# A change to a kernel

A Trainium2 kernel in raw Bass. Each change is traced through the code before it is run; then its result is given, and at the end why.

## The inputs

From the reference program:

~~~python
D_MODEL = 1024
BATCH = 1
SEQ = 512
DEPTH = 1
HEAD_DIM = 64
NSA_HEADS = 8
NSA_KV = 2
SWA_HEADS = 8
SWA_KV = 1
CMP_STRIDE = 16
CMP_LEN = 2 * CMP_STRIDE
CMP_HIDDEN = 256
SEL_LEN = 64
SEL_TOPN = 16
SEL_LOCAL = 2
NSA_WINDOW = 512
SWA_WINDOW = 128
Q_BLOCK = 128
D_FF = 2816
ROPE_THETA = 10000.0
RMS_EPS = 1e-6
FFN_HALF = 0.5
NEG_INF = -1e30
FORCE = 1e9
NSA_Q_W = NSA_HEADS * HEAD_DIM
NSA_KV_W = NSA_KV * HEAD_DIM
NSA_GATE_W = 3 * NSA_HEADS
SWA_Q_W = SWA_HEADS * HEAD_DIM
SWA_KV_W = SWA_KV * HEAD_DIM
IN_WIDTHS = (NSA_Q_W, NSA_KV_W, NSA_KV_W, NSA_KV_W, NSA_KV_W, NSA_KV_W, NSA_KV_W, NSA_GATE_W,
             SWA_Q_W, SWA_KV_W, SWA_KV_W, D_MODEL, D_MODEL)
DEPTH_2 = 2
DN_HEADS = 4
DN_DK = 128
DN_DV = 128
DN_QK = DN_HEADS * DN_DK
DN_V = DN_HEADS * DN_DV
DN_CONV = 5
CHUNK = 64
N_DIR = 2
CF_WIDTH = 512
CF_CONV = 31
N_BRANCH = 2
EPS = 1e-6
D_IN = sum(SIZES)
_drawn_inputs = setup_inputs
def setup_inputs(seed=0):
    out = dict(first_inputs(seed))
    for name, value in second_inputs(seed + 1).items():
        if name != "x":
            out[name + "_2"] = value
    return out
def setup_inputs(seed=0):
    import zlib
    import numpy as np
    out = dict(_drawn_inputs(seed))
    spreads = {}
    factors = {'norm_ffn1': 5.194,
     'norm_mix': 8.0,
     'cmp_pe_k': 8.0,
     'cmp_pe_v': 11.509,
     'swa_sinks': 41.733,
     'norm_ffn2': 6.222,
     'cf_conv_b_2': 5.419,
     'cf_ln_w_2': 3.728,
     'cf_ln_b_2': 8.0,
     'gate_b_2': 8.0,
     'dn_norm_w_2': 3.007}
    for name, (base, spread) in spreads.items():
        noise = np.random.default_rng([zlib.crc32(name.encode()), seed]).standard_normal(out[name].shape)
        drawn = base * np.exp(spread * noise) if base else spread * noise
        out[name] = jnp.asarray(drawn.astype(out[name].dtype))
    for name, factor in factors.items():
        out[name] = (out[name] * factor).astype(out[name].dtype)
    return out
~~~

## The kernel

This version passes the check below. Parts that the changes do not touch are left out, as marked.

~~~python
from contextlib import ExitStack, contextmanager
import numpy as np
import concourse.bass as bass
from concourse import mybir
F32 = mybir.dt.float32
F32R = mybir.dt.float32r
I32 = mybir.dt.int32
U8 = mybir.dt.uint8
ALU = mybir.AluOpType
ACT = mybir.ActivationFunctionType
AX = mybir.AxisListType
P = 128
S = 512
NT = S // P
D = 1024
KD = D // P
FF = 2816
NF = FF // P
HD = 64
# ... lines 20 to 22 left out
CMP_N = 31
DN_H = 4
CF_TAPS = 31
CF_PAD = CF_TAPS // 2
QKV_TAPS = 5
QKV_PAD = QKV_TAPS // 2
N_LAYER = 2
# ... lines 30 to 44 left out
LCOLS = {}
# ... lines 46 to 48 left out
    LCOLS[_name] = (_at, _n)
    _at += _n
N_LCOLS = _at
MATS = ["ident", "ones", "rot", "tri_f", "tri_b", "negstrict_f", "negstrict_b"]
LEVELS = [1, 2, 4, 8, 16, 32, 64]
# ... lines 54 to 69 left out
class Counter:
    BIAS = 256
    def __init__(self, nc, sems, steps):
        self.nc, self.sems, self.steps = nc, sems, steps
# ... lines 74 to 77 left out
        self.found = {}
    def inc(self, key, ins, n=1):
        ins.then_inc(self.sems[key], n)
        self.count[key] = self.count[key].add(n)
        return Tok(key, self.count[key])
    def wait(self, eng, *toks):
        for t in toks:
            if t is not None:
                assert t.lin.const >= 0, (t.key, t.lin.const)
                eng.wait_ge(self.sems[t.key], t.lin.value())
    def now(self, *keys):
        return [Tok(k, self.count[k]) for k in keys]
    def mark(self, name, tok):
        start = self.loops[-1][1]
        self.loops[-1][2][name] = (tok.key, tok.lin.const - start[tok.key].const)
    def prev(self, name):
        loop, start, _, reg = self.loops[-1]
        key, off = self.steps.get(loop, {}).get("marks", {}).get(name, ("pe", 0))
        per = self.steps.get(loop, {}).get("per", {}).get(key, 0)
        return Tok(key, start[key].add(off - per).term(reg, per))
    @contextmanager
    def loop(self, name, n):
        per = self.steps.get(name, {}).get("per", {})
        start = dict(self.count)
        if self.loops:
            self.settle()
            start = dict(self.count)
        with self.nc.Fori(0, n) as reg:
            self.count = {k: c.term(reg, per.get(k, 0)) for k, c in start.items()}
            marks = {}
            self.loops.append((name, start, marks, reg))
            yield reg
            self.loops.pop()
# ... lines 111 to 117 stand in the diff
        return (ctx or top).enter_context(nc.sbuf_tensor(name, shape, dt, side=side))
    names = ["pe", "act", "dve", "pool", "whi", "wlo", "used"]
    sems = {k: top.enter_context(nc.semaphore("s_" + k)) for k in names}
    landed = [top.enter_context(nc.semaphore(f"s_landed{i}")) for i in range(RING)]
    s_par = top.enter_context(nc.semaphore("s_par"))
    s_lpar = top.enter_context(nc.semaphore("s_lpar"))
    s_aux = top.enter_context(nc.semaphore("s_aux"))
    s_out = top.enter_context(nc.semaphore("s_out"))
    C = Counter(nc, sems, steps)
# ... lines 127 to 129 left out
    C.settle = lambda: settle_all()
    def PE(ins): return C.inc("pe", ins)
    def A(ins): return C.inc("act", ins)
    def V(ins): return C.inc("dve", ins)
    def G(ins): return C.inc("pool", ins)
    def need(eng, *toks): C.wait(eng, *toks)
# ... lines 136 to 139 left out
    def settle_pe():
        pe.matmul(ps[:, 7, 0:2], mat("ident"), mats[:, 0, 0:2], start=True, stop=True)
    def settle_dve(n):
        V(dve.tensor_copy(epsc[:, 2 + n:3 + n], epsc[:, 0:1]))
    def rendezvous():
        for eng, own in ((pe, "pe"), (act, "act"), (dve, "dve"), (pool, "pool")):
            need(eng, *C.now(*[k for k in ("pe", "act", "dve", "pool", "used")]))
    h = sb("h", [P, KD, S])
    xh = sb("xh", [P, KD, S], F32R)
    xl = sb("xl", [P, KD, S], F32R)
    raw = sb("raw", [P, RING, UNIT])
    whi = sb("whi", [P, RING, UNIT], F32R)
    wlo = sb("wlo", [P, RING, UNIT], F32R)
    cols = sb("cols", [P, N_COLS])
    mats = sb("mats", [P, len(MATS), P])
    lcol = sb("lcol", [P, N_LCOLS])
# ... lines 156 to 161 stand in the diff
    def lcl(name, i=0, n=1):
        return lcol[:, LCOLS[name][0] + i:LCOLS[name][0] + i + n]
    def mat(name):
        return mats[:, MATS.index(name), :]
    for i in range(RING):
# ... lines 167 to 170 left out
    act.dma_start(lcols[:], a["lcols"]).then_inc(s_par, 16)
    c0 = V(dve.memset(epsc[:, 0:1], EPS))
    c0 = V(dve.memset(epsc[:, 1:2], 1.0))
    for eng in (pe, act, dve, pool):
        eng.wait_ge(s_par, 64)
        need(eng, c0)
    def split_unit(unit):
# ... lines 178 to 181 left out
        hi = Tok("whi", unit.add(C.BIAS + 1))
# ... lines 183 to 189 left out
    def stream(tiles):
# ... lines 191 to 194 left out
        for t, (out, hi, lo, first, last, waits) in enumerate(tiles):
# ... lines 196 to 198 left out
            pe.matmul(out, wh[:, 0:m], hi, start=first, stop=False)
            pe.matmul(out, wh[:, 0:m], lo, start=False, stop=False)
            ins = pe.matmul(out, wl[:, 0:m], hi, start=False, stop=last)
        C.count["unit"] = unit.add(1)
        return C.inc("used", ins)
    def stream_x(out, waits=(), ready=None):
# ... lines 205 to 246 stand in the diff
        for k, src in enumerate(srcs):
            t = A(act.copy(hi[:, k, :], src))
            need(dve, t)
            V(dve.tensor_tensor(lo[:, k, :], src, hi[:, k, :].bitcast(F32), ALU.subtract))
    def ffn(name, gain):
        ready = norm_to_x(lambda k: col(gain, k))
        with ExitStack() as mem:
            mid = sb(name + "_mid", [P, NF, S], ctx=mem)
            sil = sb(name + "_sil", [P, 2, S], ctx=mem)
            mh = sb(name + "_mh", [P, 2, S], F32R, ctx=mem)
            ml = sb(name + "_ml", [P, 2, S], F32R, ctx=mem)
            last = None
            with C.loop(name + "_up", NF // 2) as i:
                for s in range(2):
                    g, u = ps[:, 2 * s, :], ps[:, 2 * s + 1, :]
                    free = C.prev(f"mid{s}")
                    tg = stream_x(g, [free], ready if s == 0 else None)
                    need(act, tg, free)
                    ts = A(act.activation(sil[:, s, :], g, ACT.Silu))
                    tu = stream_x(u)
                    need(dve, ts, tu)
                    last = V(dve.tensor_tensor(mid[:, i * 2 + s, :], sil[:, s, :], u, ALU.mult))
                    C.mark(f"mid{s}", last)
            rendezvous()
            def down(f, s, first, last_f, free):
                need(act, free)
                hi = A(act.copy(mh[:, s, :], mid[:, f, :]))
                need(dve, hi)
                lo = V(dve.tensor_tensor(ml[:, s, :], mid[:, f, :], mh[:, s, :].bitcast(F32), ALU.subtract))
                return stream([(ps[:, d, :], mh[:, s, :], ml[:, s, :], first, last_f, [lo] if d == 0 else [])
                               for d in range(KD)])
            down(0, 0, True, False, None)
            down(1, 1, False, False, None)
            with C.loop(name + "_down", (NF - 6) // 4) as i:
                t = []
                for s in range(4):
                    free = C.prev(f"u{s + 2}") if s < 2 else t[s - 2]
                    t.append(down(i * 4 + 2 + s, s % 2, False, False, free))
                    C.mark(f"u{s}", t[-1])
            used = C.count["used"]
            t = [Tok("used", used.add(-1)), Tok("used", used)]
            for s in range(4):
                t.append(down(NF - 4 + s, s % 2, False, s == 3, t[s]))
            done = C.now("used")
            for d in range(KD):
                need(dve, *done)
                V(dve.scalar_tensor_tensor(out=h[:, d, :], in0=ps[:, d, :], scalar=0.5, in1=h[:, d, :],
                                           op0=ALU.mult, op1=ALU.add))
            rendezvous()
# ... lines 296 to 302 left out
    def rope_tables(cosT, sinT, tmp):
# ... lines 304 to 315 left out
        for out, shift in ((sinT, 0.0), (cosT, 0.25)):
# ... lines 317 to 320 left out
            src = tmp[:, 1, :]
            for cc in (c1, c2, c3):
# ... lines 323 to 325 left out
                src = tmp[:, 3, :]
# ... lines 327 to 333 left out
    def mixer():
        ready = norm_to_x(lambda k: col("norm_mix", k))
        mem = ExitStack()
        qall = sb("qall", [P, 8, S], ctx=mem)
        m_att = ExitStack()
        kd = sb("kd", [P, 5, S], ctx=m_att)
        kcc = sb("kcc", [P, 2, 32], ctx=m_att)
        vcc = sb("vcc", [32, 2, HD], ctx=m_att)
        vtok = sb("vtok", [P, NT, 2, P], ctx=m_att)
        vsw = sb("vsw", [P, NT, P], ctx=m_att)
# ... lines 344 to 348 left out
        m_prj = ExitStack()
# ... lines 350 to 361 left out
        act.dma_start(msk[:], a["masks"]).then_inc(s_lpar, 16)
        act.dma_start(w1[:], a["w1"][0]).then_inc(s_lpar, 16)
        act.dma_start(w2k[:], a["w2k"]).then_inc(s_lpar, 16)
        act.dma_start(w2v[:], a["w2v"]).then_inc(s_lpar, 16)
        rope_tables(cosT[:], sinT[:], tmp)
        for eng in (pe, act, dve, pool):
            eng.wait_ge(s_lpar, 64)
# ... lines 369 to 389 left out
        done = []
# ... lines 391 to 426 left out
        for w in range(2):
            if w == 1:
                need(act, *C.now("pe"))
                act.dma_start(w1[:], a["w1"][1]).then_inc(s_lpar, 16)
                pe.wait_ge(s_lpar, 80)
# ... lines 432 to 437 left out
            for m in range(2):
                for lp in range(16):
                    ins = pe.matmul(ps[:, 7, m * 64:m * 64 + 62], w1[:, lp, m * P:(m + 1) * P],
# ... lines 441 to 459 left out
            if w == 0:
                for m in range(2):
                    ins = pe.matmul(ps[:, 6, 0:62], w2k[:, m, :], hid[:, m, 0:62], start=m == 0, stop=m == 1)
# ... lines 463 to 466 left out
                r = PE(pe.matmul(ps[:, 6, 64:126], mat("rot"), xr[:, 0, 0:62], start=True, stop=True))
                need(dve, r)
                for g in range(2):
# ... lines 470 to 474 left out
                    V(dve.tensor_tensor(kcc[:, g, 0:31], tmp[:, 0, o:o + 31], tmp[:, 1, o:o + 31], ALU.add))
            else:
                for g in range(2):
                    for m in range(2):
                        ins = pe.matmul(ps[0:31, 5 - g, 0:HD], hid[:, m, 31 * g:31 * g + 31],
                                        w2v[:, m, :], start=m == 0, stop=m == 1)
                    t = PE(ins)
                    need(act, t)
# ... lines 483 to 498 stand in the diff
        ce = sb("ce", [P, 2, NT, 32], ctx=m_att)
        cst = sb("cst", [P, 3, 2, NT], ctx=m_att)
        qS, kS = rt[:, 0, :], rt[:, 1:3, :]
        kcS = sb("kcS", [P, 32], ctx=m_att)
        vS = sb("vS", [P, NT, 2, HD], ctx=m_att)
        vcS = sb("vcS", [32, HD], ctx=m_att)
        gS = sb("gS", [P, NT, 3, 2], ctx=m_att)
        skS = sb("skS", [P, 2], ctx=m_att)
        st = sb("st", [P, 2, 5, 4], ctx=m_att)
        def heads(branches, qchunk):
            steps_ = [(hh, i) for hh in range(2) for i in range(NT)]
# ... lines 510 to 513 left out
            def score(n):
# ... lines 515 to 520 left out
                for br in range(2 if nsa else 1):
                    ins = pe.matmul(ps[:, 2 * p + br, 0:(j1 - j0) * P], q, kS[b:b + 64, br, j0 * P:j1 * P],
                                    start=True, stop=True)
                scored[n] = PE(ins)
            def softmax(n):
# ... lines 526 to 533 left out
                if nsa:
                    banks = ps[:, 2 * p:2 * p + 2, :]
                    last = banks[:, :, w - P:w]
                    mask = causal.unsqueeze(1).broadcast_to([P, 2, P])
                else:
                    banks = ps[:, 2 * p:2 * p + 1, :]
                    last = banks[:, 0, 0:w]
# ... lines 541 to 543 left out
                mx, nm, sm, rs, wt = (st[:, p, r, :] for r in range(5))
# ... lines 545 to 572 left out
            def turn(n):
# ... lines 574 to 579 left out
                for br in range(2 if nsa else 1):
                    for j in range(j1 - j0):
                        ins = pe.transpose(ps[:, 5 + br, j * P:(j + 1) * P],
# ... lines 583 to 592 left out
            def apply(n):
# ... lines 594 to 602 left out
                for k, (v, w) in enumerate(terms):
                    ins = pe.matmul(out, v, w, start=k == 0, stop=k == len(terms) - 1)
                pved[n] = PE(ins)
            def compressed():
                for hh in range(2):
                    for i in range(NT):
                        ins = pe.matmul(ps[:, 4 + 3 * hh, 32 * i:32 * i + CMP_N], qS[64 * hh:64 * hh + 64, i * P:(i + 1) * P],
# ... lines 610 to 633 left out
                for hh in range(2):
                    for i in range(NT):
                        ins = pe.transpose(ps[0:31, 5 + hh, i * P:(i + 1) * P], ce[:, hh, i, 0:CMP_N], mat("ident"))
# ... lines 637 to 657 left out
        with C.loop("nsa_group", 2) as g:
# ... lines 659 to 665 left out
            with C.loop("nsa_pair", 2) as c:
                rendezvous()
                G(pool.tensor_copy(qS, qall[:, g * 2 + c, :]))
                for dst, br in ((2, 0), (0, 1), (1, 2)):
                    V(dve.tensor_copy(gS[:, :, dst, :], gts_v[:, :, br, bass.ds(g * 4 + c * 2, 2)]))
                rendezvous()
                heads(3, g * 2 + c)
        rendezvous()
        G(pool.tensor_copy(kS[:, 0, :], kd[:, 4, :]))
        V(dve.tensor_copy(vS[:, :, 0, :], vsw[:, :, 0:HD]))
        with C.loop("swa_pair", 4) as c:
            rendezvous()
            G(pool.tensor_copy(qS, qall[:, c + 4, :]))
            V(dve.tensor_copy(skS[:], cols[:, bass.ds(c * 2 + COLS["sinks"][0], 2)]))
            rendezvous()
# ... lines 681 to 690 stand in the diff
        merge("m1", oh, ol, None)
        mem.close()
    def merge(name, fh, fl, gate_b):
        with ExitStack() as mem:
            yh = sb(name + "_yh", [P, KD, S], F32R, mem)
            yl = sb(name + "_yl", [P, KD, S], F32R, mem)
            sg = sb(name + "_sg", [P, 2, 2, S], ctx=mem)
            gb = sb(name + "_gb", [P, 2, 4], ctx=mem)
            ym = rt
            rendezvous()
            with C.loop(name + "_gate", 2) as i:
                if gate_b:
                    for r in range(2):
                        need(dve, *C.now("act"))
                        tb = V(dve.tensor_copy(gb[:, r, :], gate_b(r, i)))
                    need(act, tb)
                done = []
                for s in range(4):
                    p = s % 2
                    free = done[s - 2] if s >= 2 else C.prev(f"y{s + 2}")
                    bank = 4 * p
                    for r in range(2):
                        t = stream_x(ps[:, bank + r, :], [free])
                        need(act, t, free)
                        ts = A(act.activation(sg[:, p, r, :], ps[:, bank + r, :], ACT.Sigmoid,
                                              bias=gb[:, r, s:s + 1] if gate_b else 0.0))
# ... lines 717 to 725 left out
                    t = A(act.copy(yh[:, i * 4 + s, :], ym[:, p, :]))
                    need(dve, t)
                    done.append(V(dve.tensor_tensor(yl[:, i * 4 + s, :], ym[:, p, :],
                                                    yh[:, i * 4 + s, :].bitcast(F32), ALU.subtract)))
                    C.mark(f"y{s}", done[-1])
            rendezvous()
            with C.loop(name + "_out", 2) as i:
                for s in range(4):
                    t = stream([(ps[:, s, :], yh[:, k, :], yl[:, k, :], k == 0, k == KD - 1,
                                 [C.prev(f"h{s}")] if k == 0 else []) for k in range(KD)])
                    need(dve, t)
                    C.mark(f"h{s}", V(dve.tensor_tensor(h[:, i * 4 + s, :], h[:, i * 4 + s, :], ps[:, s, :],
                                                        ALU.add)))
# ... lines 739 to 770 stand in the diff
        o = sb("o", [P, 4, S], ctx=keep)
# ... lines 772 to 792 stand in the diff
                xa, xb = xh[:, k, j * P:(j + 1) * P], xl[:, k, j * P:(j + 1) * P]
                pe.matmul(out, xa, wabh[:, k, :], start=k == 0, stop=False)
# ... lines 795 to 812 stand in the diff
        need(act, ab_done)
        A(act.activation(bt, raw_ab[:, :, 8:16], ACT.Sigmoid))
        t = A(act.activation(v[7][:, 0, :], lcl("a_log", 0, 8), ACT.Exp))
        need(dve, t)
        chain = [
            lambda: V(dve.tensor_tensor(v[0], raw_ab[:, :, 0:8], tok8(lcl("dt_bias", 0, 8)), ALU.add)),
            lambda: V(dve.tensor_scalar(v[1], v[0], -1.0, None, ALU.mult)),
            lambda: V(dve.tensor_tensor(v[1], v[0], v[1], ALU.max)),
            lambda: A(act.activation(v[2], v[1], ACT.Exp, scale=-1.0)),
            lambda: V(dve.tensor_scalar(v[3], v[2], 1.0, None, ALU.add)),
            lambda: V(dve.tensor_scalar(v[4], v[3], -1.0, 1e-30, ALU.add, ALU.add)),
            lambda: V(dve.reciprocal(v[4], v[4])),
# ... lines 825 to 829 left out
            lambda: V(dve.scalar_tensor_tensor(out=gl, in0=v[5], scalar=-1.0, in1=tok8(v[7][:, 0, :]), op0=ALU.mult,
                                               op1=ALU.mult)),
        ]
        for f in chain:
# ... lines 834 to 862 stand in the diff
                t = stream_x(ps[:, s, :], [C.prev(f"cp{s}")])
                need(act, t, conv[s - 2] if s >= 2 else C.prev(f"conv{s + 2}"))
                t = A(act.copy(cp[:, p, QKV_PAD:QKV_PAD + S], ps[:, s, :]))
                C.mark(f"cp{s}", t)
                need(dve, t, outs[s - 2] if s >= 2 else C.prev(f"out{s + 2}"))
                for k in range(QKV_TAPS):
                    w = tap[:, s * QKV_TAPS + k:s * QKV_TAPS + k + 1]
                    if k == 0:
                        t = V(dve.tensor_scalar(acc[:, p, :], cp[:, p, k:k + S], w, None, ALU.mult))
                    else:
# ... lines 873 to 940 stand in the diff
        need(act, *C.now("dve"))
        need(dve, *C.now("dve"))
        fh = sb("fh", [P, 8, S], F32R, wide, side="right")
        fl = sb("fl", [P, 8, S], F32R, wide, side="right")
        split_into(fh, fl, [o[:, c, :] for c in range(4)] + [cu[:, c, :] for c in range(4)])
        rendezvous()
        keep.close()
        merge("m2", fh, fl, lambda r, i: lcol[:, bass.ds(i * 4 + 8 * r + LCOLS["gate_b"][0], 4)])
        wide.close()
    def delta(qkv, gl, bt, o, levels):
        mem = ExitStack()
        bufs = [[sb(f"dl{d}_{n}", [P, DN_H, P], ctx=mem) for n in range(9)] + [
            rt[:, 2 * d + r, :].rearrange("p (h c) -> p h c", h=DN_H) for r in range(2)] for d in range(2)]
        sm = sb("dl_small", [P, 2, 8, DN_H], ctx=mem)
        def direction(d, i):
# ... lines 956 to 964 left out
            def per_head(f):
                for hd in range(DN_H):
                    ins = f(hd)
                return PE(ins)
            tk = G(pool.tensor_copy(KT[:] if d < 2 else KT, k))
            tv = A(act.copy(Y[:], v_))
            V(dve.tensor_copy(gs, gl[:, tile, 4 * d:4 * d + 4]))
            tg = V(dve.tensor_copy(be, bt[:, tile, 4 * d:4 * d + 4]))
# ... lines 973 to 987 left out
            ts = V(dve.tensor_tensor(DT[:], B4[0], heads4(gc), ALU.subtract))
# ... lines 989 to 1020 left out
            tv = A(act.copy(vt[:], B4[1]))
            yield
            ti = V(dve.tensor_copy(T[:], all_heads(mat("ident"))))
# ... lines 1024 to 1083 left out
        with C.loop("chunk", NT) as i:
            rendezvous()
            gens = [direction(0, i), direction(1, i)]
            live = True
            while live:
                live = False
                for g in gens:
                    if next(g, "end") != "end":
# ... lines 1092 to 1135 stand in the diff
        k, n = w.shape
        return w.reshape(k // P, P, n // P, P).transpose(2, 1, 0, 3).reshape(n // P, P, k)
    def down(w):
        return w.reshape(w.shape[0] // P, P, D)
    def pairs(*ws):
        return np.stack(ws, 1).reshape(-1, P, ws[0].shape[-1])
    def ffn(g, u, d):
        return [pairs(proj(g), proj(u)), down(d)]
    units = ffn(x["ffn1_gate"][0], x["ffn1_up"][0], x["ffn1_down"][0])
# ... lines 1145 to 1147 left out
    both = np.concatenate([sv, ng, sv[:, :40]], 1)
    units += [proj(nq), proj(sq), proj(ksl), proj(kwn), proj(np.concatenate([sk, sk], 1)), proj(kc), proj(vc),
              proj(vsl), proj(vwn), proj(both)]
    ab = np.concatenate([proj(x["w_branch_a"][0]), proj(x["w_branch_b"][0])], 2)
    units += [pairs(proj(ga), proj(gb), ab), proj(x["w_out"][0])]
    units += ffn(x["ffn2_gate"][0], x["ffn2_up"][0], x["ffn2_down"][0])
    wab = []
    for l in range(N_LAYER):
        w = x["w_in_2"][l]
        qkv, za, al, bl, val, glu, zb, gt = np.split(w, np.cumsum((1536, 512, 8, 8, 512, 512, 512)), axis=1)
        wab.append(np.concatenate([al, bl], 1).reshape(KD, P, 16).transpose(1, 0, 2))
        g = gt.reshape(D, 2, D)
        out = np.concatenate([proj(x["w_dn_out_2"][l]), proj(x["w_cf_out_2"][l])], 2)
        units += [pairs(proj(glu), proj(val)), proj(za), proj(zb), proj(qkv),
                  pairs(proj(g[:, 0]), proj(g[:, 1]), out), proj(x["w_out_2"][l])]
    stream = np.concatenate(units)
    assert stream.shape == (N_UNITS, P, UNIT), stream.shape
    stream = np.concatenate([stream, stream[:SPARE]])
    def c(v):
        return np.asarray(v).reshape(-1, P).T
    def wide(v):
        return np.broadcast_to(np.asarray(v).reshape(1, -1), (P, np.asarray(v).size))
# ... lines 1170 to 1172 left out
    inv = (np.float32(10000.0) ** (-np.arange(half, dtype=f) / f(half))).astype(f)
    parts = {"norm_ffn1": c(x["norm_ffn1"][0]), "norm_mix": c(x["norm_mix"][0]), "norm_ffn2": c(x["norm_ffn2"][0]),
             "norm_final": c(x["norm_final"]), "final2": c(x["final_norm_w_2"]), "sinks": wide(x["swa_sinks"][0]),
             "pe_k": pe2(x["cmp_pe_k"][0]), "pe_v": pe2(x["cmp_pe_v"][0]), "inv_freq": np.tile(inv, 4).reshape(P, 1)}
    cols = np.concatenate([parts[n] for n in COLS], 1).astype(f)
    lc = []
    for l in range(N_LAYER):
# ... lines 1180 to 1185 left out
        lc.append(np.concatenate([parts[n] for n in LCOLS], 1))
# ... lines 1187 to 1193 left out
    m = {"ident": np.eye(P), "ones": np.ones((P, P)), "rot": rot,
         "tri_f": i[:, None] <= i[None, :], "tri_b": i[:, None] >= i[None, :],
         "negstrict_f": -1.0 * (i[:, None] < i[None, :]), "negstrict_b": -1.0 * (i[:, None] > i[None, :])}
    mats = np.stack([m[n] for n in MATS], 1).astype(f)
    lev = []
    for b in LEVELS:
        blk = i // b
# ... lines 1201 to 1207 stand in the diff
    band = np.where((s - P <= q) & (s > q), 0.0, NEG)
    t = np.arange(S).reshape(NT, P).T[:, :, None]
    n = np.arange(32)[None, None, :]
    vis = np.where((16 * n + 31 <= t) & (n < CMP_N), 0.0, NEG).reshape(P, -1)
    valid = (np.arange(S).reshape(NT, P).T >= 31) * 1.0
    masks = np.concatenate([causal, band, vis, valid], 1).astype(f)
# ... lines 1214 to 1217 left out
    return {"stream": ca(stream), "xT": ca(x["x"][0].T.reshape(KD, P, S).transpose(1, 0, 2)), "cols": ca(cols),
            "lcols": ca(np.stack(lc, 1)), "mats": ca(mats), "levels": ca(levels), "masks": ca(masks),
            "w1": ca(np.stack(w1)), "w2k": ca(w2k), "w2v": ca(w2[1]), "wab": ca(np.stack(wab)),
            "pos": ca(np.tile(x["positions"].reshape(1, S), (P, 1)))}
def kernel(**inputs):
# ... lines 1223 to 1225 left out
    def fresh():
        nc = bacc.Bacc("TRN2", target_bir_lowering=False, num_devices=1)
        a = {n: nc.dram_tensor("in_" + n, v.shape, mybir.dt.from_np(v.dtype), kind="ExternalInput").ap()
             for n, v in arrays.items()}
        a["outT"] = nc.dram_tensor("outT", (P, KD, S), F32, kind="ExternalOutput").ap()
# ... lines 1231 to 1238 stand in the diff
~~~

## The check

Each version is built for the chip and then run in the instruction-level simulator with its race detector on. The run must end, and the outputs must be finite and agree with the reference within bounds. A version can fail by a data race, a semaphore race, a deadlock, NaN or inf, wrong values, a read of memory that it has not written, or a refusal by the build. The simulator fills memory that was never written with NaN and refuses most reads of bytes that still belong to an earlier tile. The race detector takes semaphore waits and drains, with what follows from them, as order. Queue order serves between TensorE's matmuls and transposes, except in the row-tile case below; on another engine it does not order a compute instruction's write after an earlier compute instruction's read, whatever the distance. It also counts as data races, when nothing orders them, two engines on one PSUM bank and 32-partition quadrant, reads included; two matmuls from different row tiles of one tiling mode into one bank and quadrant; and two Pool instructions in which different Q7 cores both read or both write the same 16 partitions, the cores being counted from each operand's start partition. A wait on an engine's compute instruction covers its earlier compute instructions. Most reads of SBUF or PSUM bytes last written under another tensor's name are refused, padding included.

## Change 1, to the kernel above

~~~diff
--- before.py
+++ after.py
@@ -111,7 +111,7 @@
             self.found[name] = {
                 "per": {k: c.const - start[k].const for k, c in self.count.items()}, "marks": marks}
         self.count = {k: c.add(n * per.get(k, 0)) for k, c in start.items()}
-def program(nc, a, steps, stage):
+def program(nc, a, steps):
     pe, act, dve, pool, sp = nc.tensor, nc.scalar, nc.vector, nc.gpsimd, nc.sync
     top = ExitStack()
     def sb(name, shape, dt=F32, ctx=None, side=None):
@@ -156,6 +156,7 @@
     lcols = sb("lcols", [P, N_LAYER, N_LCOLS])
     rt = sb("rt", [P, 4, S])
     epsc = sb("epsc", [P, 6])
+    scl = sb("scl", [P, 8 * NT])
     ps = top.enter_context(nc.psum_tensor("ps", [P, 8, S], F32))
     def col(name, i=0, n=1):
         return cols[:, COLS[name][0] + i:COLS[name][0] + i + n]
@@ -205,42 +206,47 @@
         tiles = [(out, xh[:, k, :], xl[:, k, :], k == 0, k == KD - 1,
                   (list(waits) if k == 0 else []) + ([ready[k]] if ready else [])) for k in range(KD)]
         return stream(tiles)
-    def rms_scale(src, n, total, psb, deps):
-        acc = None
-        sq_done, add_done = [], []
-        for k in range(n):
-            if k >= 2:
-                need(act, add_done[k - 2])
-            need(act, *deps(k))
-            sq_done.append(A(act.activation(rt[:, k % 2, :], src(k), ACT.Square)))
-            need(dve, sq_done[k])
-            if k == 0:
-                acc = V(dve.tensor_copy(rt[:, 2, :], rt[:, 0, :]))
-            else:
-                need(dve, acc)
-                acc = V(dve.tensor_tensor(rt[:, 2, :], rt[:, 2, :], rt[:, k % 2, :], ALU.add))
-            add_done.append(acc)
-        need(pe, acc)
-        t = PE(pe.matmul(psb, mat("ones"), rt[:, 2, :], start=True, stop=True))
-        need(act, t)
-        t = A(act.activation(rt[:, 0, :], psb, ACT.Sqrt, bias=epsc[:, 0:1], scale=1.0 / total))
+    def token_sums(out, squares, first, last):
+        for j in range(NT):
+            ins = pe.matmul(out[:, j:j + 1], squares[:, j * P:(j + 1) * P], mat("ones")[:, 0:1],
+                            start=first and j == 0, stop=last, skip_group_check=True)
+        return PE(ins)
+    def spread(out, colsum):
+        for j in range(NT):
+            ins = pe.matmul(out[:, j * P:(j + 1) * P], colsum[:, j:j + 1].broadcast_to([P, P]), mat("ident"),
+                            start=True, stop=True)
+        return PE(ins)
+    def inverse_root(dst, sums, total):
+        t = A(act.activation(dst, sums, ACT.Sqrt, bias=epsc[:, 0:1], scale=1.0 / total))
         need(dve, t)
-        return V(dve.reciprocal(rt[:, 3, :], rt[:, 0, :]))
-    def norm_to_x(gain):
+        return V(dve.reciprocal(dst, dst))
+    def rms_scale():
+        sums = []
+        for k in range(KD):
+            need(act, sums[k - 4] if k >= 4 else None)
+            t = A(act.activation(rt[:, k % 4, :], h[:, k, :], ACT.Square))
+            need(pe, t)
+            sums.append(token_sums(ps[:, 6, 0:NT], rt[:, k % 4, :], k == 0, k == KD - 1))
+        need(act, sums[-1])
+        t = inverse_root(scl[:, 0:NT], ps[:, 6, 0:NT], D)
+        need(pe, t)
+        return spread(ps[:, 7, :], scl[:, 0:NT])
+    def norm_to_x(gain, beside=None):
         rendezvous()
-        rs = rms_scale(lambda k: h[:, k, :], KD, D, ps[:, 7, :], lambda k: ())
-        need(dve, rs)
+        if beside:
+            beside()
+        need(dve, rms_scale())
         lo, ready = [], []
         for k in range(KD):
-            if k >= 2:
-                need(dve, lo[k - 2])
-            y = V(dve.scalar_tensor_tensor(out=rt[:, k % 2, :], in0=h[:, k, :], scalar=gain(k),
-                                           in1=rt[:, 3, :], op0=ALU.mult, op1=ALU.mult))
+            need(dve, lo[k - 4] if k >= 4 else None)
+            y = V(dve.scalar_tensor_tensor(out=rt[:, k % 4, :], in0=h[:, k, :], scalar=gain(k),
+                                           in1=ps[:, 7, :], op0=ALU.mult, op1=ALU.mult))
             need(act, y)
-            hi = A(act.copy(xh[:, k, :], rt[:, k % 2, :]))
-            need(dve, hi)
-            lo.append(V(dve.tensor_tensor(xl[:, k, :], rt[:, k % 2, :], xh[:, k, :].bitcast(F32),
-                                          ALU.subtract)))
+            hi = A(act.copy(xh[:, k, :], rt[:, k % 4, :]))
+            eng, note = (dve, V) if k % 2 == 0 else (pool, G)
+            need(eng, hi)
+            lo.append(note(eng.tensor_tensor(xl[:, k, :], rt[:, k % 4, :], xh[:, k, :].bitcast(F32),
+                                             ALU.subtract)))
             ready.append(lo[-1])
         return ready
     def split_into(hi, lo, srcs):
@@ -483,16 +489,6 @@
                     A(act.copy(vcc[0:31, g, :], ps[0:31, 5 - g, 0:HD]))
         rendezvous()
         m_prj.close()
-        if stage == 21:
-            for c in range(4):
-                V(dve.tensor_copy(h[:, c, :], qall[:, c, :])); V(dve.tensor_copy(h[:, 4 + c, :], kd[:, c, :]))
-            rendezvous()
-            for g in range(2):
-                V(dve.tensor_copy(h[:, 4, 32*g:32*g+31], kcc[:, g, 0:31]))
-                V(dve.tensor_copy(h[0:31, 5, 64*g:64*g+64], vcc[0:31, g, :]))
-            V(dve.tensor_copy(h[:, 6, :].rearrange("p (a b)->p a b",a=4), vtok[:, :, 1, :]))
-            V(dve.tensor_copy(h[:, 7, :].rearrange("p (a b)->p a b",a=4), vsw[:]))
-            return mem
         pr = sb("pr", [P, 2, 2 * S], ctx=m_att)
         pt = sb("pt", [P, 2, 2, S], ctx=m_att)
         ptc = sb("ptc", [32, 2, S], ctx=m_att)
@@ -681,10 +677,6 @@
             heads(1, c + 4)
         rendezvous()
         m_att.close()
-        if stage == 22:
-            for c in range(8):
-                V(dve.tensor_copy(h[:, c, :], qall[:, c, :]))
-            return mem
         oh = sb("oh", [P, 8, S], F32R, mem)
         ol = sb("ol", [P, 8, S], F32R, mem)
         split_into(oh, ol, [qall[:, c, :] for c in range(8)])
@@ -739,32 +731,22 @@
             rendezvous()
     def norm_h(gain):
         rendezvous()
-        rs = rms_scale(lambda k: h[:, k, :], KD, D, ps[:, 7, :], lambda k: ())
-        need(dve, rs)
+        need(dve, rms_scale())
         for k in range(KD):
-            V(dve.scalar_tensor_tensor(out=h[:, k, :], in0=h[:, k, :], scalar=gain(k), in1=rt[:, 3, :],
+            V(dve.scalar_tensor_tensor(out=h[:, k, :], in0=h[:, k, :], scalar=gain(k), in1=ps[:, 7, :],
                                        op0=ALU.mult, op1=ALU.mult))
         rendezvous()
-    def lane_scale(src, p, total, deps):
+    def chunk_sums(c, src, bank, deps=()):
         need(act, *deps)
-        t = A(act.activation(rt[:, p, :], src, ACT.Square))
+        t = A(act.activation(rt[:, c % 4, :], src, ACT.Square))
         need(pe, t)
-        t = PE(pe.matmul(ps[:, 4 + p, :], mat("ones"), rt[:, p, :], start=True, stop=True))
-        need(act, t)
-        t = A(act.activation(rt[:, p, :], ps[:, 4 + p, :], ACT.Sqrt, bias=epsc[:, 0:1], scale=1.0 / total))
-        need(dve, t)
-        return V(dve.reciprocal(rt[:, p, :], rt[:, p, :]))
+        return token_sums(ps[:, bank, c * NT:(c + 1) * NT], rt[:, c % 4, :], True, True)
     def heads4(row):
         return row.unsqueeze(2).broadcast_to([P, DN_H, P])
     def all_heads(m):
         return m.unsqueeze(1).broadcast_to([P, DN_H, P])
     def layer(l, wab, levels):
-        t = V(dve.tensor_copy(lcol[:], lcols[:, l, :]))
-        for eng in (act, pool):
-            need(eng, t)
-        need(dve, t)
-        ready = norm_to_x(lambda k: lcl("norm", k))
-        keep, wide = ExitStack(), ExitStack()
+        keep, wide, m_prj = ExitStack(), ExitStack(), ExitStack()
         za = sb("za", [P, 4, S], ctx=keep)
         zb = sb("zb", [P, 4, S], ctx=keep)
         cu = sb("cu", [P, 4, S], ctx=keep)
@@ -772,21 +754,36 @@
         small = sb("small", [P, 10, NT, 8], ctx=keep)
         gl, bt = small[:, 8], small[:, 9]
         qkv = sb("qkv", [P, 12, S], ctx=wide, side="right")
-        m_prj = ExitStack()
         up = sb("up", [P, 4, S + 2 * CF_PAD], ctx=m_prj)
         cp = sb("cp", [P, 2, S + 2 * QKV_PAD], ctx=m_prj)
         acc = sb("acc", [P, 4, S], ctx=m_prj)
         wabh = sb("wabh", [P, KD, 16], F32R, m_prj)
         wabl = sb("wabl", [P, KD, 16], F32R, m_prj)
         tap = sb("tap", [P, 4 * QKV_TAPS], ctx=m_prj)
-        z0 = V(dve.memset(up[:], 0.0))
-        z0 = V(dve.memset(cp[:], 0.0))
-        V(dve.memset(o[:], 0.0))
-        wsrc = wab[:, l, :].rearrange("p (k n) -> p k n", k=KD)
-        t = V(dve.tensor_copy(wabh[:], wsrc))
-        need(dve, t)
-        t = V(dve.tensor_tensor(wabl[:], wsrc, wabh[:].bitcast(F32), ALU.subtract))
-        need(pe, t, *ready, *C.now("act", "dve"))
+        tap2 = sb("tap2", [P, 17], ctx=m_prj)
+        def beside():
+            t = G(pool.tensor_copy(lcol[:], lcols[:, l, :]))
+            for pad, buf in ((CF_PAD, up), (QKV_PAD, cp)):
+                G(pool.memset(buf[:, :, 0:pad], 0.0))
+                G(pool.memset(buf[:, :, pad + S:], 0.0))
+            wsrc = wab[:, l, :].rearrange("p (k n) -> p k n", k=KD)
+            t = G(pool.tensor_copy(wabh[:], wsrc))
+            need(pool, t)
+            G(pool.tensor_tensor(wabl[:], wsrc, wabh[:].bitcast(F32), ALU.subtract))
+            G(pool.memset(o[:], 0.0))
+            for eng in (act, dve, pe):
+                need(eng, *C.now("pool"))
+        ready = norm_to_x(lambda k: lcl("norm", k), beside)
+        with C.loop("glu", 2) as i:
+            for s in range(2):
+                free = C.prev(f"u{s}")
+                tg = stream_x(ps[:, 2 * s, :], [free], ready if s == 0 else None)
+                need(act, tg, free)
+                ts = A(act.activation(acc[:, s, :], ps[:, 2 * s, :], ACT.Sigmoid))
+                tv = stream_x(ps[:, 2 * s + 1, :])
+                need(dve, ts, tv)
+                C.mark(f"u{s}", V(dve.tensor_tensor(up[:, i * 2 + s, CF_PAD:CF_PAD + S], acc[:, s, :],
+                                                    ps[:, 2 * s + 1, :], ALU.mult)))
         for j in range(NT):
             out = ps[:, 6, 16 * j:16 * j + 16]
             for k in range(KD):
@@ -795,18 +792,6 @@
                 pe.matmul(out, xa, wabl[:, k, :], start=False, stop=False)
                 ins = pe.matmul(out, xb, wabh[:, k, :], start=False, stop=k == KD - 1)
         ab_done = PE(ins)
-        need(act, z0)
-        need(dve, z0)
-        with C.loop("glu", 2) as i:
-            for s in range(2):
-                free = C.prev(f"u{s}")
-                tg = stream_x(ps[:, 2 * s, :], [free])
-                need(act, tg, free)
-                ts = A(act.activation(acc[:, s, :], ps[:, 2 * s, :], ACT.Sigmoid))
-                tv = stream_x(ps[:, 2 * s + 1, :])
-                need(dve, ts, tv)
-                C.mark(f"u{s}", V(dve.tensor_tensor(up[:, i * 2 + s, CF_PAD:CF_PAD + S], acc[:, s, :],
-                                                    ps[:, 2 * s + 1, :], ALU.mult)))
         raw_ab = ps[:, 6, 0:16 * NT].rearrange("p (t n) -> p t n", t=NT)
         v = [small[:, n] for n in range(8)]
         tok8 = lambda c: c.unsqueeze(1).broadcast_to([P, NT, 8])
@@ -834,29 +819,24 @@
             t = f()
             need(act, t)
             need(dve, t)
-        rendezvous()
-        zs = []
-        for part, z in enumerate((za, zb)):
-            for s in range(4):
-                t = stream_x(ps[:, s, :], [zs[s]] if part else [])
-                need(act, t)
-                zs.append(A(act.activation(z[:, s, :], ps[:, s, :], ACT.Silu)))
-            last = {}
-            for k in range(CF_TAPS):
-                for c in (2 * part, 2 * part + 1):
-                    src, w = up[:, c, k:k + S], lcl("cf_w", CF_TAPS * c + k)
-                    if k == 0:
-                        last[c] = V(dve.tensor_scalar(cu[:, c, :], src, w, lcl("cf_b", c), ALU.mult, ALU.add))
-                    else:
-                        need(dve, last[c])
-                        last[c] = V(dve.scalar_tensor_tensor(out=cu[:, c, :], in0=src, scalar=w, in1=cu[:, c, :],
-                                                             op0=ALU.mult, op1=ALU.add))
-        need(pe, *zs[4:])
+        last = {}
+        def cf_tap(c, k, w=None, bias=None):
+            src, dst, w = up[:, c, k:k + S], cu[:, c, :], lcl("cf_w", CF_TAPS * c + k) if w is None else w
+            need(dve, last.get("cf"))
+            if k == 0:
+                t = V(dve.tensor_scalar(dst, src, w, lcl("cf_b", c) if bias is None else bias, ALU.mult, ALU.add))
+            else:
+                t = V(dve.scalar_tensor_tensor(out=dst, in0=src, scalar=w, in1=dst, op0=ALU.mult, op1=ALU.add))
+            last["cf"] = t
+        need(pe, *C.now("dve"))
         with C.loop("qkv", 3) as i:
             need(dve, *C.now("act", "dve"))
-            tw = V(dve.tensor_copy(tap[:, 0:4 * QKV_TAPS],
-                                   lcol[:, bass.ds(i * (4 * QKV_TAPS) + LCOLS["qkv_w"][0], 4 * QKV_TAPS)]))
+            V(dve.tensor_copy(tap[:, 0:4 * QKV_TAPS],
+                              lcol[:, bass.ds(i * (4 * QKV_TAPS) + LCOLS["qkv_w"][0], 4 * QKV_TAPS)]))
+            V(dve.tensor_copy(tap2[:, 0:16], lcol[:, bass.ds(i * CF_TAPS + LCOLS["cf_w"][0], 16)]))
+            tw = V(dve.tensor_copy(tap2[:, 16:17], lcol[:, bass.ds(i + LCOLS["cf_b"][0], 1)]))
             need(dve, tw)
+            last.clear()
             conv, outs = [], []
             for s in range(4):
                 p = s % 2
@@ -873,68 +853,80 @@
                         need(dve, t)
                         t = V(dve.scalar_tensor_tensor(out=acc[:, p, :], in0=cp[:, p, k:k + S], scalar=w,
                                                        in1=acc[:, p, :], op0=ALU.mult, op1=ALU.add))
+                    if k < 4:
+                        n = 4 * s + k
+                        cf_tap(i, n, tap2[:, n:n + 1], tap2[:, 16:17])
                 conv.append(t)
                 C.mark(f"conv{s}", t)
                 need(act, t)
                 outs.append(A(act.activation(qkv[:, i * 4 + s, :], acc[:, p, :], ACT.Silu)))
                 C.mark(f"out{s}", outs[-1])
-        rendezvous()
+        last.clear()
+        last["cf"] = C.now("dve")[0]
+        taps = [(c, k) for k in range(16, CF_TAPS) for c in range(3)] + [(3, k) for k in range(CF_TAPS)]
+        n_taps = -(-len(taps) // 8)
+        banks, squares = {}, []
+        for n in range(8):
+            z, s = (za, zb)[n // 4], n % 4
+            t = stream_x(ps[:, s, :], [banks[s] if n >= 4 else C.now("act")[0]])
+            squares.append(chunk_sums(n, qkv[:, n, :], 6, [squares[n - 4]] if n >= 4 else []))
+            need(act, t)
+            banks[s] = A(act.activation(z[:, s, :], ps[:, s, :], ACT.Silu))
+            for c, k in taps[n * n_taps:(n + 1) * n_taps]:
+                cf_tap(c, k)
+        need(act, squares[-1])
+        need(dve, *C.now("dve"))
+        t = inverse_root(scl[:], ps[:, 6, 0:8 * NT], 1.0)
+        need(pe, t)
+        scaled = []
         for c in range(8):
-            t = lane_scale(qkv[:, c, :], c % 2, 1.0, C.now("dve") if c >= 2 else [])
-            need(dve, t)
-            V(dve.scalar_tensor_tensor(out=qkv[:, c, :], in0=qkv[:, c, :], scalar=P ** -0.5 if c < 4 else 1.0,
-                                       in1=rt[:, c % 2, :], op0=ALU.mult, op1=ALU.mult))
-        def channel_sum(src, bank):
-            t = V(dve.tensor_tensor(acc[:, 0, :], src(0), src(1), ALU.add))
-            for c in (2, 3):
-                need(dve, t)
-                t = V(dve.tensor_tensor(acc[:, 0, :], acc[:, 0, :], src(c), ALU.add))
-            need(pe, t)
-            return PE(pe.matmul(ps[:, bank, :], mat("ones"), acc[:, 0, :], start=True, stop=True))
-        rendezvous()
-        t = channel_sum(lambda c: cu[:, c, :], 6)
+            if c >= 2:
+                need(pe, scaled[c - 2])
+            need(dve, spread(ps[:, 4 + c % 2, :], scl[:, c * NT:(c + 1) * NT]))
+            scaled.append(V(dve.scalar_tensor_tensor(
+                out=qkv[:, c, :], in0=qkv[:, c, :], scalar=P ** -0.5 if c < 4 else 1.0, in1=ps[:, 4 + c % 2, :],
+                op0=ALU.mult, op1=ALU.mult)))
+        need(pe, *C.now("dve", "act"))
+        for c in range(4):
+            t = token_sums(ps[:, 6, 0:NT], cu[:, c, :], c == 0, c == 3)
+        need(act, t)
+        t = A(act.mul(scl[:, 0:NT], ps[:, 6, 0:NT], -1.0 / (4 * P)))
+        need(pe, t)
+        t = spread(ps[:, 7, :], scl[:, 0:NT])
         need(dve, t)
         for c in range(4):
-            t = V(dve.scalar_tensor_tensor(out=cu[:, c, :], in0=ps[:, 6, :], scalar=-1.0 / (4 * P), in1=cu[:, c, :],
-                                           op0=ALU.mult, op1=ALU.add))
+            t = V(dve.tensor_tensor(cu[:, c, :], ps[:, 7, :], cu[:, c, :], ALU.add))
+            need(act, t)
+            t = A(act.activation(rt[:, c, :], cu[:, c, :], ACT.Square))
+            need(pe, t)
+            t = token_sums(ps[:, 6, 0:NT], rt[:, c, :], c == 0, c == 3)
         need(act, t)
+        t = inverse_root(scl[:, 0:NT], ps[:, 6, 0:NT], 4 * P)
+        need(pe, t)
+        t = spread(ps[:, 5, :], scl[:, 0:NT])
+        need(dve, t)
+        done = []
         for c in range(4):
-            t = A(act.activation(up[:, c, 0:S], cu[:, c, :], ACT.Square))
-        need(dve, t)
-        t = channel_sum(lambda c: up[:, c, 0:S], 7)
-        need(act, t)
-        t = A(act.activation(rt[:, 0, :], ps[:, 7, :], ACT.Sqrt, bias=epsc[:, 0:1], scale=1.0 / (4 * P)))
-        need(dve, t)
-        t = V(dve.reciprocal(rt[:, 1, :], rt[:, 0, :]))
-        need(dve, t)
+            t = V(dve.tensor_tensor(cu[:, c, :], cu[:, c, :], ps[:, 5, :], ALU.mult))
+            need(act, t)
+            done.append(A(act.activation(cu[:, c, :], cu[:, c, :], ACT.Silu, bias=lcl("ln_b", c),
+                                         scale=lcl("ln_w", c))))
         for c in range(4):
-            t = V(dve.tensor_tensor(cu[:, c, :], cu[:, c, :], rt[:, 1, :], ALU.mult))
-            need(act, t)
-            t = A(act.activation(cu[:, c, :], cu[:, c, :], ACT.Silu, bias=lcl("ln_b", c), scale=lcl("ln_w", c)))
-            need(dve, t)
+            need(dve, done[c])
             V(dve.tensor_tensor(cu[:, c, :], cu[:, c, :], zb[:, c, :], ALU.mult))
         rendezvous()
         m_prj.close()
-        if stage == 41:
-            for c in range(8):
-                V(dve.tensor_copy(h[:, c, :], qkv[:, 4 + c, :] if c < 4 else cu[:, c - 4, :]))
-            rendezvous()
-            need(dve, *C.now("dve"))
-            V(dve.tensor_copy(h[:, 1, 0:32].rearrange("p (t n)->p t n", t=4), gl))
-            V(dve.tensor_copy(h[:, 1, 32:64].rearrange("p (t n)->p t n", t=4), bt))
-            rendezvous(); wide.close(); keep.close()
-            return
         delta(qkv, gl, bt, o, levels)
         wide.close()
-        if stage == 42:
-            for c in range(8):
-                V(dve.tensor_copy(h[:, c, :], o[:, c % 4, :]))
-            rendezvous(); keep.close()
-            return
         for c in range(4):
-            t = lane_scale(o[:, c, :], c % 2, float(P), C.now("dve") if c >= 2 else [])
-            need(dve, t)
-            t = V(dve.scalar_tensor_tensor(out=o[:, c, :], in0=o[:, c, :], scalar=lcl("dn_w"), in1=rt[:, c % 2, :],
+            t = chunk_sums(c, o[:, c, :], 6)
+        need(act, t)
+        t = inverse_root(scl[:, 0:4 * NT], ps[:, 6, 0:4 * NT], P)
+        need(pe, t)
+        for c in range(4):
+            t = spread(ps[:, c, :], scl[:, c * NT:(c + 1) * NT])
+            need(dve, t)
+            t = V(dve.scalar_tensor_tensor(out=o[:, c, :], in0=o[:, c, :], scalar=lcl("dn_w"), in1=ps[:, c, :],
                                            op0=ALU.mult, op1=ALU.mult))
             need(dve, t)
             V(dve.tensor_tensor(o[:, c, :], o[:, c, :], za[:, c, :], ALU.mult))
@@ -1092,44 +1084,37 @@
                         live = True
         rendezvous()
         mem.close()
-    def finish(mem=None):
+    def finish():
         store_h()
-        if mem is not None:
-            mem.close()
         top.close()
         return C.found
-    if stage != 44 and stage != 41 and stage != 42:
-        ffn("ffn1", "norm_ffn1")
-        if stage == 1:
-            return finish()
-        mem = mixer()
-        if stage in (2, 21, 22):
-            return finish(mem)
-        ffn("ffn2", "norm_ffn2")
-        norm_h(lambda k: col("norm_final", k))
-        if stage == 3:
-            return finish()
+    ffn("ffn1", "norm_ffn1")
+    mixer()
+    ffn("ffn2", "norm_ffn2")
+    norm_h(lambda k: col("norm_final", k))
     wab = sb("wab", [P, N_LAYER, KD * 16])
     levels = sb("levels", [P, 2, len(LEVELS), P], U8)
     act.dma_start(wab[:], a["wab"].rearrange("l p k n -> p l (k n)")).then_inc(s_lpar, 16)
-    act.dma_start(levels[:], a["levels"]).then_inc(s_lpar, 16)
-    for eng in (pe, act, dve, pool):
-        eng.wait_ge(s_lpar, 112 if stage == 99 else 32)
-    rendezvous()
-    with C.loop("layer", 1 if stage in (41, 42) else N_LAYER) as l:
+    with ExitStack() as mem:
+        masks = sb("levels_f", [P, 2, len(LEVELS), P], ctx=mem)
+        act.dma_start(masks[:], a["levels"]).then_inc(s_lpar, 16)
+        for eng in (pe, act, dve, pool):
+            eng.wait_ge(s_lpar, 112)
+        V(dve.tensor_copy(levels[:], masks[:]))
+        rendezvous()
+    with C.loop("layer", N_LAYER) as l:
         layer(l, wab, levels)
-    if stage in (44, 99):
-        norm_h(lambda k: col("final2", k))
+    norm_h(lambda k: col("final2", k))
     return finish()
-def build(nc, a, stage=99):
+def build(nc, a):
     steps = {}
     for _ in range(6):
         scratch = a["fresh"]()
-        found = program(scratch[0], scratch[1], steps, stage)
+        found = program(scratch[0], scratch[1], steps)
         if found == steps:
             break
         steps = found
-    assert program(nc, a, steps, stage) == steps
+    assert program(nc, a, steps) == steps
 def layout(x):
     f = np.float32
     def proj(w):
@@ -1201,7 +1186,7 @@
         sib = (blk[:, None] // 2 == blk[None, :] // 2)
         lev.append(sib & (blk[:, None] > blk[None, :]))
     lev = np.stack(lev, 1)
-    levels = np.stack([lev, lev.transpose(2, 1, 0)], 1).astype(np.uint8)
+    levels = np.stack([lev, lev.transpose(2, 1, 0)], 1).astype(f)
     q, s = i[:, None], i[None, :]
     causal = np.where(s > q, NEG, 0.0)
     s = np.arange(2 * P)[None, :]
@@ -1231,8 +1216,7 @@
         a["fresh"] = fresh
         return nc, a
     nc, a = fresh()
-    build(nc, a, STAGE)
+    build(nc, a)
     r = run_bass_kernel_spmd(nc, [{"in_" + n: v for n, v in arrays.items()}], core_ids=[0])
     out = r.results[0]["outT"]
     return np.ascontiguousarray(out.transpose(1, 0, 2).reshape(D, S).T).reshape(1, S, D)
-STAGE = 99
~~~

### Trace

1. The hunks in order.
 - `program`, `build`, `kernel`: the `stage` argument and its early returns go.
 - `scl` [P, 32] fp32 is new, 128 bytes a partition.
 - `rms_scale`, `token_sums`, `spread`, `inverse_root`: sums go to bank 6 columns, the spread scale to bank 7; `rt` slots 0 to 3 and `scl` are used.
 - `norm_to_x`: reads the scale from bank 7, uses four `rt` slots, odd `xl` chunks go to Pool; a `beside` hook runs after the rendezvous.
 - `norm_h`: scale from bank 7. `chunk_sums` replaces `lane_scale`.
 - `layer`: allocations come first, `tap2` [P, 17] is new, setup moves to Pool, glu comes before the `wab` matmuls, the za/zb streams move behind the qkv loop, and the convolution taps spread over both.
 - Layer norm and delta norm: banks 0 to 7, `scl`.
 - Tail: `levels_f` fp32 loaded, then copied to uint8 `levels`. `layout`: `levels` becomes fp32.

2. Does `token_sums` add correctly in a shared bank? For k=0, j=0 carries `start`, which clears the bits of bank 6 over four quadrants; j=1 to 3 find clear bits and overwrite. For k=1 to 7 all four columns accumulate. The Trainium skill's PSUM page describes just this idiom for disjoint columns. In `chunk_sums` each chunk has `first=True`: data of earlier chunks stays, only bits go, and nothing accumulates later. The values are right: lhsT is squares [channel, token], so column j holds the sums of tokens 128j to 128j+127.

3. Does `spread` give each token's scale in every row? out[m, n] = sum over k of colsum[k] * ident[k, n] = colsum[n]. Yes, in four 128-column pieces of one 2 KiB bank, each completed before the next start.

4. Reuse of `rt` in `rms_scale`: k=4 waits `sums[0]`, the PE reader of slot 0. In `norm_to_x`, the first DVE write follows the wait on `spread`, which on PE follows every square's reading. k=4 waits `lo[0]`, k=5 waits `lo[1]` on Pool; the ACT reader of a slot precedes its `lo` through `need(eng, hi)`. DVE takes one PSUM input with `h` in SBUF, and Pool touches only SBUF. Legal and ordered.

5. Bank 7 remains in use by DVE until k=7. In ffn and glu the first stream goes to bank 0 and waits `ready[0]` to `ready[7]`, so later PE work follows. The mixer's projection lines are left out; no verdict from them.

6. `beside`: Pool copies `lcol`, memsets the pads of `up` (15 columns each side) and `cp` (2 each side), writes `wabh`, waits for it, writes `wabl`, clears `o`; act, dve and pe then wait for `C.now("pool")`. The rendezvous stands before it, so bytes of the previous trip are free. Interiors: glu writes `up` 0 to 3, ACT writes `cp` before each use. Every byte read is written first.

7. The removed `need(pe, t, *ready, ...)`: `xh` and `xl` are covered because glu's first trip passes `ready` for s=0; the `wab` matmuls follow on PE. Bank 6 was last read by the Sqrt, which precedes the reciprocal that `spread` waited for. That place is in order.

8. The removed rendezvous before the qkv loop: `need(pe, *C.now("dve"))` covers glu's DVE reads and, through the chain's waits, the ACT reads of banks 0, 2 and 6. The loop begins with `need(dve, *C.now("act", "dve"))`, covering `acc`, `tap2` and the interior of `up`.

9. Taps: in trip i, n = 4*s + k runs 0 to 15 on channel block i, with `tap2[:, 16:17]` as bias at n=0. The remainder is 15*3 + 31 = 76 taps, ten per turn over 8 turns, so all are covered; (3, 0) comes before (3, 1). Each waits for the one before.

10. `chunk_sums(n, qkv[:, n, :], ...)` for n=0 has no own wait. Is the ACT write of `qkv` chunk 0 ordered? Chunks 0 to 7 are written in trips 0 and 1. Trip 2 opens with DVE waiting on ACT, and ACT then waits on DVE's `conv` tokens of trip 2, so the writes are covered. `rt` reads by Pool are covered through PE, which waited for `ready`.

11. Which weights does each stream take? Each `stream` call takes a unit and ends with `C.count["unit"] = unit.add(1)`; the calls carry no weight name, so units go by position. In `layout`, layer units are `[pairs(proj(glu), proj(val)), proj(za), proj(zb), proj(qkv), ...]`: 8 units, 4, 4, 12. The version before streamed glu, then za and zb (part 0 and 1), then qkv: a match.

12. The new order on the same list, counted from the layer's start: glu takes units 0 to 7. The qkv loop then takes units 8 to 19: trip 0 gets za's four, trip 1 zb's four, trip 2 the first four of qkv (the query heads). The loop over `(za, zb)` takes units 20 to 27, which hold the k and v projections. Is the list reordered anywhere? The `layout` hunk changes only `levels`; the `units +=` lines stand unchanged. So q is made of za weights, k of zb weights, v of q weights, and the gates of k and v weights. The total of 28 still matches, so nothing stalls or runs short, and the merge afterwards gets its right units.

13. Is the result finite? The projections are of usual size, q and k are normalised with `EPS`, and the decay gates come from `wab`, which is untouched. Finite, and far from the reference in both layers.

14. Remaining places. In the za/zb loop PE waits for the act count (n<4) or `banks[s]`, so banks 0 to 3 are free. The spreads on banks 4 and 5 wait for `scaled[c - 2]`. `scl` is rewritten by ACT only after a PE token later than the spreads that read it. Layer norm: bank 6 after the wait on act.mul, bank 5 after `C.now("dve", "act")`. Closed.

15. `levels_f`: s_lpar reaches 64 + 16 + 16 + 16 = 112, which PE, ACT, DVE and Pool await; DVE then copies 0/1 to uint8 and the rendezvous precedes release. 7168 bytes, live only between ffn2 and the layers.

16. Weighing: no race, missing write or illegal operand shows in the printed lines. The mismatch between the streaming order and `layout` is certain on every schedule and gives finite wrong numbers. The forecast is wrong values.

Verdict before the run: it gives wrong values (chance of passing: 4 in 100).

### Result

The version failed with a data race.

~~~text
PsumBankConflict: PSUM bank conflict (core 0): DVE READ(ps) and the earlier PE WRITE(ps) both use PSUM bank 7, partitions 0-31, and nothing orders them: the earlier instruction is PE instruction #5221 and engine DVE is only synchronized with PE instructions through #5220.
Prior Instruction I-6837 :  PE Matmult out=[dt.float32@ps_set+3584:[[4096, 128], [1, 2]]] in=[dt.float32@mats_set:[[896, 128], [1, 2]], dt.float32@mats_set:[[896, 128], [1, 128]]] start_tensor_calc=True stop_tensor_calc=True tile_size=(128, 128) tile_position=(0, 0) 
Current Instruction I-6753 : DVE TensorScalarPtr wait:S[s_pe]>=R[DVE_tmp_6750] out=[dt.float32@rt_set:[[2048, 128], [1, 512]]] in=[dt.float32@h_set:[[4096, 128], [1, 512]], dt.float32@lcol_set:[[237, 128], [1, 1]], dt.float32@ps_set+3584:[[4096, 128], [1, 512]]] op0=AluOpType.mult reverse0=False op1=AluOpType.mult reverse1=False apply_transpose=False is_tensor_scalar_addr=False is_scalar_tensor_tensor=True is_tensor_tensor_scan=False negate_second_output=False  update:S[s_dve]++1
~~~

## Trying a fix

DVE's `norm_to_x` product reads bank 7 while PE #5221 writes it; DVE is synchronized only through PE #5220. The `lcol` operand marks the layer norm. Output `ps_set+3584`, two columns, both inputs from `mats`, matches `settle_pe`. `C.loop("glu", 2)` lies inside "layer", so it calls `settle` before the first `stream_x` can wait for `ready`. PE runs from `spread` into that matmul. The change moved the scale to bank 7 and dropped `need(pe, t, *ready, ...)`, which step 7 cleared. PE must await every `ready` token before entering the loop; a wait inside it comes too late. Other changed settle points follow a rendezvous or a DVE wait. Separately, steps 11 and 12 found the weight order wrong; `layout` must put qkv before za and zb.

~~~diff
--- before.py
+++ after.py
@@ -775,4 +775,5 @@
                 need(eng, *C.now("pool"))
         ready = norm_to_x(lambda k: lcl("norm", k), beside)
+        need(pe, *ready)
         with C.loop("glu", 2) as i:
             for s in range(2):
@@ -1144,5 +1145,5 @@
         g = gt.reshape(D, 2, D)
         out = np.concatenate([proj(x["w_dn_out_2"][l]), proj(x["w_cf_out_2"][l])], 2)
-        units += [pairs(proj(glu), proj(val)), proj(za), proj(zb), proj(qkv),
+        units += [pairs(proj(glu), proj(val)), proj(qkv), proj(za), proj(zb),
                   pairs(proj(g[:, 0]), proj(g[:, 1]), out), proj(x["w_out_2"][l])]
     stream = np.concatenate(units)
~~~

Each `ready` token follows its DVE read of bank 7, so the settling matmul comes after all eight reads. The wait adds no increment, and its producers need nothing from later PE work, so neither counts nor progress change. The reordered list still holds 28 units before the merge and matches glu, qkv, za, zb. What remains is a race hidden further on, likely in the rewritten layer or in a left-out line; the printed waits show none. Chance of passing: 83 in 100.

The patched version passed the check.

The pass confirms both hunks together; neither was tested alone, nor was the patched version run on a chip. The wait cures the race. "PE must await every `ready` token" is too strong: `ready[7]` alone follows all eight reads, through `hi` and DVE's order. Spreading the layer's scale into bank 5 would also keep the settling matmul off its bank; for the mixer it would rest on left-out lines. That `settle` reaches `settle_pe` rests on the left-out body of `settle_all`.

## Why change 1 failed

The message's rule decides: PE and DVE may not use one PSUM bank and quadrant unordered. The Trainium skill's PSUM page agrees: a TensorE write against a VectorE read there at the same time raises `PSUM_COLLISION` and spoils reads. Before the change the scale lay in `rt[:, 3, :]`, and PE waited for `ready` before the loop. Settle also overwrites the scales of tokens 0 and 1. A chip is exposed to harm (not run).

The weight order has its own rule: `stream` takes units by position, so `layout` must list them in the order of the calls.

The trace in hindsight. Step 5 went wrong: "In ffn and glu the first stream goes to bank 0 and waits `ready[0]` to `ready[7]`, so later PE work follows." It took the stream for PE's next instruction. For ffn that holds, since its loop is outermost. For glu the line `if self.loops: self.settle()` acts first; it, `C.settle = lambda: settle_all()` and `settle_pe` were all printed.

Step 7 examined the removed wait only for `xh`, `xl` and bank 6, and called the place in order without asking about bank 7. Step 16's "no race" fell with them.

The stream-order fault of steps 11 and 12 holds by the printed code, but the first run stopped on the race, so its wrong values were never seen. The patched version does not have it: its `layout` puts `proj(qkv)` before `proj(za), proj(zb)`.

To carry over. When a value moves into PSUM or a wait is removed, list every access by another engine to that bank and quadrant, including helper matmuls issued on entry to a nested loop, and find what orders each against the value's writer and readers.
